# A change to a kernel

A Trainium2 kernel in Tile for eight cores. Each change is traced through the code before it is run; then its result is given, and at the end why.

## The inputs

From the reference program:

~~~python
D_MODEL = 1024
BATCH = 1
SEQ = 512
DEPTH = 1
EPS = 1e-6
N_SUB = 3
D_FF = 2816
CHUNK = 64
HG_HEADS = 4
HG_DK = 128
HG_DV = 128
HG_QK = HG_HEADS * HG_DK
HG_WIDTH = HG_HEADS * HG_DV
GLA_HEADS = 4
GLA_DK = 64
GLA_DV = 128
GLA_K = GLA_HEADS * GLA_DK
GLA_V = GLA_HEADS * GLA_DV
GLA_RANK = 16
GLA_NORMALIZER = 16.0
IN_SPLITS = (HG_QK, HG_QK, HG_WIDTH, HG_WIDTH,
             GLA_K, GLA_K, GLA_V, GLA_V, GLA_RANK,
             D_MODEL, D_MODEL)
IN_WIDTH = sum(IN_SPLITS)
IN_OFFSETS = tuple(int(o) for o in np.cumsum(IN_SPLITS)[:-1])
kernel_name = 'hybrid_hgrn2_gla_macaron_adaln'
_drawn_inputs = setup_float32
def setup_float32(seed: int = 0) -> dict:
    key = jax.random.key(0)
    ks = jax.random.split(key, 20)
    D = D_MODEL
    def w(k, shape, fan_in, s=1.0):
        return jax.random.normal(k, shape, jnp.float32) * (s * fan_in ** -0.5)
    return {
        'x': jax.random.normal(ks[0], (BATCH, SEQ, D), jnp.float32),
        'c': jax.random.normal(ks[1], (BATCH, D), jnp.float32),
        'w_ada': w(ks[2], (DEPTH, D, N_SUB * 3 * D), D, 0.5),
        'b_ada': 0.02 * jax.random.normal(ks[3], (DEPTH, N_SUB * 3 * D), jnp.float32),
        'norm_gains': 1.0 + 0.02 * jax.random.normal(ks[4], (DEPTH, N_SUB, D), jnp.float32),
        'ffn1_w_in': w(ks[5], (DEPTH, D, 2 * D_FF), D),
        'ffn1_w_down': w(ks[6], (DEPTH, D_FF, D), D_FF),
        'w_in_mix': w(ks[7], (DEPTH, D, IN_WIDTH), D),
        'w_gk_up': w(ks[8], (DEPTH, GLA_RANK, GLA_K), GLA_RANK),
        'b_gk_up': 0.1 * jax.random.normal(ks[9], (DEPTH, GLA_K), jnp.float32),
        'lb_logits': 0.5 * jax.random.normal(ks[10], (DEPTH + 1, HG_QK), jnp.float32),
        'hg_norm': 1.0 + 0.02 * jax.random.normal(ks[11], (DEPTH, HG_DV), jnp.float32),
        'gla_norm': 1.0 + 0.02 * jax.random.normal(ks[12], (DEPTH, GLA_DV), jnp.float32),
        'w_up_hg': w(ks[13], (DEPTH, HG_WIDTH, D), HG_WIDTH),
        'w_up_gla': w(ks[14], (DEPTH, GLA_V, D), GLA_V),
        'w_out': w(ks[15], (DEPTH, D, D), D),
        'ffn2_w_in': w(ks[16], (DEPTH, D, 2 * D_FF), D),
        'ffn2_w_down': w(ks[17], (DEPTH, D_FF, D), D_FF),
        'final_norm': 1.0 + 0.02 * jax.random.normal(ks[18], (D,), jnp.float32),
    }
def setup_float32(seed=0):
    import zlib
    import numpy as np
    out = dict(_drawn_inputs(seed))
    spreads = {}
    factors = {'b_ada': 3.137,
     'norm_gains': 8.0,
     'b_gk_up': 8.0,
     'lb_logits': 8.0,
     'hg_norm': 8.0,
     'gla_norm': 8.0,
     'final_norm': 2.906}
    for name, (base, spread) in spreads.items():
        noise = np.random.default_rng([zlib.crc32(name.encode()), seed]).standard_normal(out[name].shape)
        drawn = base * np.exp(spread * noise) if base else spread * noise
        out[name] = __import__('jax').numpy.asarray(drawn.astype(out[name].dtype))
    for name, factor in factors.items():
        out[name] = (out[name] * factor).astype(out[name].dtype)
    return out
def setup_inputs():
    return {k: jnp.asarray(v).astype(jnp.bfloat16) for k, v in setup_float32(0).items()}
~~~

## The kernel

This version passes the check below. Parts that the changes do not touch are left out, as marked.

~~~python
import numpy as np
import ml_dtypes
from concourse import bass, mybir
BF = mybir.dt.bfloat16
F32 = mybir.dt.float32
I32 = mybir.dt.int32
ACT = mybir.ActivationFunctionType
OP = mybir.AluOpType
NC = 8
EPS = 1e-6
LEVELS = (64, 32, 16, 8, 4, 2, 1, 128)
def input_shard_spec():
# ... lines 13 to 33 left out
def _level_masks():
    m = np.zeros((128, 8, 2, 64), np.float32)
    s = np.arange(128)
    for i, l in enumerate(LEVELS[:7]):
# ... lines 38 to 43 left out
def _decay_sums():
    m = np.zeros((128, 10, 128), np.float32)
    s = np.arange(128)
    for i, l in enumerate(LEVELS[:7]):
# ... lines 48 to 55 left out
def kernel(tc, ins, outs):
    nc = tc.nc
    out = outs[0]
    G = [list(range(NC))]
    H = 2
    T = 512 // H
    W = T // NC
    class Ordered:
        def __init__(self, eng):
            self._eng = eng
        def __getattr__(self, name):
            f = getattr(self._eng, name)
            def call(*a, **k):
                r = f(*a, **k)
                return tc.keep_in_program_order(r) if hasattr(r, "ins") else r
            return call
    V, S, PE, GP = Ordered(nc.vector), Ordered(nc.scalar), Ordered(nc.tensor), Ordered(nc.gpsimd)
    SP = Ordered(nc.sync)
    pid = nc.partition_id()
    hi = pid >> 2
    j4 = pid & 3
    core_tab = nc.inline_tensor(_core_table(), name="core_tab")
    mask_tab = nc.inline_tensor(_level_masks().astype(ml_dtypes.bfloat16), name="mask_tab")
    sum_tab = nc.inline_tensor(_decay_sums().astype(ml_dtypes.bfloat16), name="sum_tab")
    eye_tab = nc.inline_tensor(np.eye(128, dtype=np.float32).astype(ml_dtypes.bfloat16), name="eye_tab")
    import contextlib
    with contextlib.ExitStack() as es:
# ... lines 83 to 89 stand in the diff
        m0_all = cp.tile([128, 8, 16], F32, name="m0_all")
        mg_all = cp.tile([128, 8, 8], F32, name="mg_all")
        m1_all = cp.tile([128, 8, 16], F32, name="m1_all")
        m2_all = cp.tile([128, 8, 32], F32, name="m2_all")
        hall = [[cp.tile([128, 8, 8, W], BF, name=f"hall{s}_{h}") for h in range(H)] for s in range(3)]
        red = [[[cp.tile([128, 8, 4, W], BF, name=f"red{s}_{h}_{q}") for q in range(2)] for h in range(H)] for s in range(3)]
        yall = [cp.tile([128, 8, T], BF, name=f"yall{h}") for h in range(H)]
        recvs = [m0_all, mg_all, m1_all, m2_all] + [t for r in hall for t in r] + [t for r in red for a in r for t in a] + yall
        ident = cp.tile([128, 128], BF, name="ident")
        vecA = cp.tile([96, 128], BF, name="vecA")
        vecB = cp.tile([16, 128], BF, name="vecB")
        cT = cp.tile([128, 1], BF, name="cT")
        xin = cp.tile([2 * W, 1024], BF, name="xin")
        ctab = cp.tile([128, 8], F32, name="ctab")
# ... lines 104 to 114 stand in the diff
        V.memset(vecB[:], 0.0)
        GP.dma_start(out=ctab[:], in_=core_tab[bass.ds(pid, 1), :, :].rearrange("o p c -> (o p) c"))
        chain = []
        def needs(d, e):
            tc.add_manual_dep(d.ins, e.ins.name, mybir.DependencyInfo(mybir.DependencyClass.Sync, mybir.DependencyReason.DATA), reason="pace")
        def wload(o, i, depth=2, after=None):
            d = SP.dma_start(out=o, in_=i)
            if after is not None:
                needs(d, after)
            if len(chain) >= depth:
                needs(d, chain[-depth])
            chain.append(d)
# ... lines 127 to 129 left out
        def load_ffn_in(name, w1, depth, pieces=((0, 0), (0, 1), (1, 0), (1, 1)), after=None):
            src = ins[name + "_w_in"][0].rearrange("(k p) n -> p k n", p=128)
            for gu, kk in pieces:
                wload(w1[:, 4 * kk:4 * kk + 4, gu, :], src[:, 4 * kk:4 * kk + 4, bass.ds(pid * 352 + gu * 2816, 352)], depth, after)
        def load_down(name, wd, depth=2):
            src = ins[name + "_w_down"][0]
# ... lines 136 to 141 left out
        mix = ins["w_in_mix"][0].rearrange("(k p) n -> p k n", p=128)
        wq = cp.tile([128, 8, 128], BF, name="wq")
        wf = cp.tile([128, 8, 128], BF, name="wf")
        wv = cp.tile([128, 8, 128], BF, name="wv")
        wg = cp.tile([128, 8, 128], BF, name="wg")
        wr = cp.tile([128, 8, 2, 128], BF, name="wr")
# ... lines 148 to 150 left out
        wout = cp.tile([128, 1024], BF, name="wout")
        def load_rest(after):
            SP.dma_start(out=vecB[0:8, :], in_=ins["final_norm"].rearrange("(k p) -> k p", p=128))
            SP.dma_start(out=vecB[8:10, :], in_=ins["lb_logits"][:, bass.ds(j4 * 128, 128)])
            SP.dma_start(out=vecB[10:11, 0:64], in_=ins["b_gk_up"][:, bass.ds(j4 * 64, 64)])
            SP.dma_start(out=vecB[11:12, :], in_=ins["hg_norm"][:, :])
            SP.dma_start(out=vecB[12:13, :], in_=ins["gla_norm"][:, :])
            SP.dma_start(out=wgku[:], in_=ins["w_gk_up"][0, :, bass.ds(j4 * 64, 64)])
            wload(wada[:, 2048:3072], ins["w_ada"][0, :, 2048:3072], 3, after)
            load_down("ffn1", w1dn, 3)
            wload(wada[:, 3072:5120], ins["w_ada"][0, :, 3072:5120], 3)
# ... lines 162 to 171 left out
            wload(wq[:, :, 0:64], mix[:, :, bass.ds(qo, 64)])
            wload(wq[:, :, 64:128], mix[:, :, bass.ds(q2, 64)])
            halves(wg, go)
            halves(wv, vo)
            wload(msum[:], sum_tab[:, :, :])
            for i in range(2):
                halves(wr[:, :, i, :], pid * 128 + 3600 + 1024 * i)
            for i in range(2):
                wload(wada[:, 5120 + 2048 * i:7168 + 2048 * i], ins["w_ada"][0, :, 5120 + 2048 * i:7168 + 2048 * i])
            wload(lmask[:], mask_tab[:, :, :, :].rearrange("p l g t -> p l (g t)"))
            wload(wup[:, 0:4, :], ins["w_up_hg"][0].rearrange("(h p) n -> p h n", p=128))
            wload(wup[:, 4:8, :], ins["w_up_gla"][0].rearrange("(h p) n -> p h n", p=128))
            wload(wout[:], ins["w_out"][0])
        def load_ffn2():
            w2in = ffn_in_tile("ffn2", wp, offset=0)
            w2dn = wp.tile([128, 3, 1024], BF, name="ffn2_dn", offset=11264)
            load_ffn_in("ffn2", w2in, 2)
            load_down("ffn2", w2dn)
            return w2in, w2dn
        ones_d = cp.tile([128, 128], BF, name="ones_d")
        ones_v = cp.tile([128, 128], BF, name="ones_v")
        epsc = cp.tile([128, 1], F32, name="epsc")
        onec = cp.tile([128, 1], F32, name="onec")
        GP.memset(ones_d[:], 1.0 / 1024)
        GP.memset(ones_v[:], 1.0 / 128)
        V.memset(epsc[:], EPS)
        V.memset(onec[:], 1.0)
        with tc.collective(replica_groups=G, shared_outs=[t[:] for t in recvs], sems=4 + 3 * H + 3 * H * 2 + 2 * H) as cc:
            semi = [0]
            def bcast(o, i, **kw):
                s = cc.sems[semi[0]]
# ... lines 203 to 217 stand in the diff
                    PE.matmul(ps[:], lhsT=ident[:], rhs=src, start=True, stop=True)
            vA = cp.tile([128, 96], F32, name="vA")
            vA8 = cp.tile([128, 72], F32, name="vA8")
            csil = cp.tile([128, 1], BF, name="csil")
            csg = cp.tile([128, 1], F32, name="csg")
            sigmoid(csg[:], cT[:], [128, 1], cp, "c")
            V.tensor_tensor(csil[:], csg[:], cT[:], OP.mult)
            tpA = ptile([128, 96], BF)
            PE.transpose(tpA[:], vecA[:], ident[0:96, 0:96])
            S.activation(vA8[:], tpA[:, 0:72], ACT.Copy, scale=0.125)
            V.tensor_copy(vA[:], tpA[:])
            modt = cp.tile([128, 72], F32, name="modt")
            gsc = cp.tile([128, 3, 8], F32, name="gsc")
            def cond(all_t, lo, n):
                mp = ptile([128, n])
                for j in range(n):
                    PE.matmul(mp[:, j:j + 1], lhsT=wada[:, 128 * (lo + j):128 * (lo + j) + 128], rhs=csil[:], start=True, stop=True)
                ms = cp.tile([128, n], F32, name=f"ms{lo}")
                done = V.tensor_tensor(ms[:], mp[:], vA8[:, lo:lo + n], OP.add)
                bcast(all_t[:], ms[:], repeat="R p j -> S p R j")
                return done
            def cond_sum(all_t, lo, n):
                V.tensor_reduce(out=modt[:, lo:lo + n], in_=all_t[:].rearrange("p r j -> p j r"), axis=mybir.AxisListType.X, op=OP.add)
            def make_gs(s):
                V.scalar_tensor_tensor(gsc[:, s, :], modt[:, 24 * s + 8:24 * s + 16], 1.0, vA[:, 72 + 8 * s:80 + 8 * s], op0=OP.add, op1=OP.mult)
            def half_gate(s):
                V.tensor_scalar(modt[:, 24 * s + 16:24 * s + 24], modt[:, 24 * s + 16:24 * s + 24], 0.5, None, OP.mult)
            load_ffn_in("ffn1", w1in, 2, ((0, 1), (1, 0)), cond(m0_all, 0, 16))
            xt = [cp.tile([128, 8, W], F32, name=f"xt{h}") for h in range(H)]
            tpx = ptile([128, 8, 2 * W], BF)
            for k in range(8):
                PE.transpose(tpx[:, k, :], xin[:, 128 * k:128 * k + 128], ident[0:2 * W, 0:2 * W])
# ... lines 250 to 252 left out
            def rstd_of(ms, n, tag):
                ln = wk.tile([128, n], F32, name="rs_ln" + tag)
                r = wk.tile([128, n], F32, name="rs_r" + tag)
                S.activation(ln[:], ms, ACT.Ln, bias=epsc[:])
                rs_done[0] = S.activation(r[:], ln[:], ACT.Exp, scale=-0.5)
                return r
            def norm_sq(h, src=None):
                sq = wk.tile([128, 8, W], BF, name="nsq")
                S.activation(sq[:], xt[h][:] if src is None else src, ACT.Square)
                return sq
            def norm_ms(sq):
                ms = ptile([128, W])
                for k in range(8):
                    PE.matmul(ms[:], lhsT=ones_d[:], rhs=sq[:, k, :], start=(k == 0), stop=(k == 7))
# ... lines 267 to 269 left out
            def norm_a(s, h):
                t1 = wk.tile([128, 8, W], F32, name="nt1")
                sq = norm_sq(h)
                GP.tensor_tensor(t1[:], xt[h][:], wide(gsc[:, s, :]), OP.mult)
                return t1, sq
            def norm_b(s, h, st):
                t1, sq = st
                r = rstd_of(norm_ms(sq)[:], W, "n")
                t2 = wk.tile([128, 8, W], F32, name="nt2")
                V.tensor_tensor(t2[:], t1[:], r[:].unsqueeze(1).to_broadcast([128, 8, W]), OP.mult)
                hb = wk.tile([128, 8, W], BF, name="nhb")
                V.tensor_tensor(hb[:], t2[:], wide(modt[:, 24 * s:24 * s + 8]), OP.add)
                if s == 1:
                    bcast(hall[s][h][:].rearrange("p a b c -> p (a b c)").rearrange("p (k r c) -> p k r c", k=8, r=8), hb[:], repeat="R p k c -> S p k R c")
                else:
                    bcast(hall[s][h][:], hb[:], repeat="R p k c -> S p R k c")
            def hmov(s, h, k):
                if s == 1:
                    return hall[s][h][:, k, :, :].rearrange("p r c -> p (r c)")
                return hall[s][h][:, :, k, :]
            def first_norms():
                sq = [norm_sq(h, tpx[:, :, h * W:(h + 1) * W]) for h in range(H)]
                cond_sum(m0_all, 0, 16)
                make_gs(0)
                ms = [norm_ms(sq[h]) for h in range(H)]
                warm(9, wada[:, 0:512])
                for h in range(H):
                    t1 = wk.tile([128, 8, W], F32, name="nt1")
                    V.tensor_tensor(t1[:], xt[h][:], wide(gsc[:, 0, :]), OP.mult)
# ... lines 299 to 301 left out
                    t2 = wk.tile([128, 8, W], F32, name="nt2")
                    V.tensor_tensor(t2[:], t1[:], r[:].unsqueeze(1).to_broadcast([128, 8, W]), OP.mult)
                    hb = wk.tile([128, 8, W], BF, name="nhb")
                    last = V.tensor_tensor(hb[:], t2[:], wide(modt[:, 0:8]), OP.add)
                    bcast(hall[0][h][:], hb[:], repeat="R p k c -> S p R k c")
                return last
            SZ = (128, 128, 96)
            def chunk_mm(s, h, w1, m, gu=None):
                z = SZ[m]
                halves = (0, 1) if gu is None else (1,)
                if gu is None:
                    gu = ptile([128, 2, T])
                for i in halves:
                    for k in range(8):
                        PE.matmul(gu[0:z, i, :], lhsT=w1[:, k, i, 128 * m:128 * m + z], rhs=hmov(s, h, k), start=(k == 0), stop=(k == 7))
                return gu
            def chunk_gate(s, h, w1, m):
                gu = ptile([128, 2, T])
                z = SZ[m]
                for k in range(8):
                    PE.matmul(gu[0:z, 0, :], lhsT=w1[:, k, 0, 128 * m:128 * m + z], rhs=hmov(s, h, k), start=(k == 0), stop=(k == 7))
                return gu
            def el1(gu, m):
                z = SZ[m]
# ... lines 326 to 333 stand in the diff
            def ffn_acts():
                return wk.tile([128, 3, T], BF, name="ffa")
            def reduce_send(s, h, mm):
                for q in range(2):
                    snd = wk.tile([128, 8, 4, W], BF, name="snd")
                    for d in range(2):
                        ps = ptile([128, 2, T])
                        for e in range(2):
                            mm(ps[:, e, :], 4 * q + 2 * d + e)
                        for e in range(2):
                            mD = 4 * q + 2 * d + e
                            gate = modt[:, 24 * s + 16 + mD:24 * s + 17 + mD]
                            dst = snd[:, :, 2 * d + e, :]
                            src = ps[:, e, :].rearrange("p (r c) -> p r c", r=8)
                            if e == 0:
                                S.activation(dst, src, ACT.Copy, scale=gate)
                            else:
                                V.tensor_scalar(dst, src, gate, None, OP.mult)
                    bcast(red[s][h][q][:], snd[:], rearrange="R p S k c -> S p R k c")
            def reduce_sum(s, h):
                for q in range(2):
                    ps = ptile([128, 4, W])
                    for r in range(8):
                        PE.matmul(ps[:], lhsT=ident[:], rhs=red[s][h][q][:, r], start=(r == 0), stop=(r == 7))
                    V.tensor_tensor(xt[h][:, 4 * q:4 * q + 4, :], xt[h][:, 4 * q:4 * q + 4, :], ps[:], OP.add)
            def ffn_down(s, h, acts, wd):
                def mm(ps, mD):
                    for m in range(3):
                        PE.matmul(ps, lhsT=wd[0:SZ[m], m, 128 * mD:128 * mD + 128], rhs=acts[0:SZ[m], m, :], start=(m == 0), stop=(m == 2))
                reduce_send(s, h, mm)
            vB = cp.tile([128, 16], F32, name="vB")
            cst = cp.tile([128, 8], F32, name="cst")
            def mix_prep():
                tpB = ptile([128, 128], BF)
                PE.transpose(tpB[:, 0:16], vecB[:], ident[0:16, 0:16])
                V.tensor_copy(vB[:], tpB[:, 0:16])
                d = wk.tile([128, 1], F32, name="lbd")
                e2 = wk.tile([128, 2], F32, name="lbe")
                V.tensor_tensor(d[:], vB[:, 8:9], vB[:, 9:10], OP.subtract)
                V.tensor_scalar(d[:], d[:], 80.0, -80.0, OP.min, OP.max)
                S.activation(e2[:, 0:1], d[:], ACT.Exp, scale=-1.0)
                S.activation(e2[:, 1:2], d[:], ACT.Exp)
                V.tensor_scalar(e2[:], e2[:], 1.0, None, OP.add)
                V.reciprocal(e2[:], e2[:])
                V.tensor_scalar(e2[:, 0:1], e2[:, 0:1], 1e-18, None, OP.max)
                V.tensor_scalar(cst[:, 0:1], e2[:, 0:1], ctab[:, 0:1], None, OP.mult)
                V.tensor_scalar(cst[:, 1:2], cst[:, 0:1], ctab[:, 1:2], None, OP.add)
                V.tensor_scalar(cst[:, 2:3], e2[:, 1:2], ctab[:, 0:1], None, OP.mult)
                V.tensor_scalar(cst[:, 3:4], vB[:, 10:11], ctab[:, 5:6], None, OP.mult)
                V.tensor_scalar(cst[:, 6:7], cst[:, 3:4], 40.0, None, OP.add)
                V.tensor_scalar(cst[:, 4:5], vB[:, 11:12], ctab[:, 0:1], None, OP.mult)
                V.tensor_scalar(cst[:, 5:6], vB[:, 12:13], ctab[:, 1:2], cst[:, 4:5], OP.mult, OP.add)
            lowT = cp.tile([16, 8, 128], BF, name="lowT")
            gku = cp.tile([16, 64], BF, name="gku")
            def mix_low():
                tpl = ptile([16, 8, 128], BF)
                for k in range(8):
                    PE.transpose(tpl[:, k, :], wlow[:, k, :], ident[:])
                S.activation(lowT[:], tpl[:], ACT.Copy)
                V.tensor_scalar(gku[:], wgku[:], ctab[0:16, 1:2], None, OP.mult)
            def mix_fold():
                we = ptile([128, 8, 64])
                for k in range(8):
                    PE.matmul(we[:, k, :], lhsT=lowT[:, k, :], rhs=gku[:], start=True, stop=True)
                GP.tensor_tensor(wf[:], wf[:], ctab[:, 0:1].unsqueeze(2).to_broadcast([128, 8, 128]), OP.mult)
                V.tensor_tensor(wf[:, :, 0:64], wf[:, :, 0:64], we[:], OP.add)
                V.tensor_scalar(sel[:, 0:64], ident[:, 64:128], ctab[:, 1:2], None, OP.mult)
                V.memset(sel[:, 64:128], 0.0)
            sel = cp.tile([128, 128], BF, name="sel")
            vtok = [cp.tile([128, 2, 128], BF, name=f"vtok{h}") for h in range(H)]
            k256 = cp.tile([128, T], BF, name="k256")
            def proj(w, h, o):
                for k in range(8):
                    PE.matmul(o, lhsT=w(k), rhs=hmov(1, h, k), start=(k == 0), stop=(k == 7))
# ... lines 408 to 459 stand in the diff
                    dps = ptile([128, 2, T])
                    for g in range(2):
                        mv = msum[:, 6:9:2, :] if (j == 3 and g == 1) else msum[:, 2 * j:2 * j + 2, :]
                        PE.matmul(dps[:, :, 128 * g:128 * g + 128], lhsT=lat[:, g, :], rhs=mv, start=True, stop=True)
                    S.activation(m.ee[:, 2 * j:2 * j + 2, :], dps[:], ACT.Exp)
                dx = ptile([128, T])
                for g in range(2):
                    both = g == h
                    PE.matmul(dx[:, 128 * g:128 * g + 128], lhsT=lat[:, g, :], rhs=msum[:, 7 + h, :], start=True, stop=not both)
# ... lines 469 to 520 stand in the diff
                    PE.matmul(o[:, 128 * g:128 * g + 128], lhsT=vtok[h][:, g, :], rhs=m.sdm[:, g, :], start=(g == 0), stop=False)
                if h == 1:
# ... lines 523 to 557 stand in the diff
                sq = norm_sq(h)
                GP.tensor_tensor(t1[:], xt[h][:], wide(vB[:, 0:8]), OP.mult)
                return t1, sq
            def final_b(h, st):
                t1, sq = st
                r = rstd_of(norm_ms(sq)[:], W, "n")
                fb = wk.tile([128, 8, W], BF, name="fb")
                V.tensor_tensor(fb[:], t1[:], r[:].unsqueeze(1).to_broadcast([128, 8, W]), OP.mult)
                return fb
            def final_t(h, fb):
                tp = ptile([128, 2, 128], BF)
                for k in range(8):
                    j = k // 2
                    PE.transpose(tp[W * j:W * j + W, k % 2, :], fb[:, k, :], ident[:], tile_position=(0, W * j))
                ob = wk.tile([128, 256], BF, name="ob")
                V.tensor_copy(ob[:], tp[:])
                return ob
            def final_send(h, ob):
                oall = hall[0][h][:].rearrange("p a b c -> p a (b c)")
                bcast(oall, ob[:], repeat="R p c -> S p R c")
            def final_store(h):
                oall = hall[0][h][:].rearrange("p a b c -> p a (b c)")
                for j in range(4):
                    eng = SP if j % 2 == 0 or h == 0 else S
                    eng.dma_start(out=out[0, h * T:(h + 1) * T, 256 * j:256 * j + 256].rearrange("(r t) c -> t r c", t=W),
                                  in_=oall[W * j:W * j + W, :, :])
            last = first_norms()
            load_rest(last)
# ... lines 586 to 599 stand in the diff
            half_gate(0)
# ... lines 601 to 609 stand in the diff
            nA = norm_a(1, 0)
            gu = chunk_gate(0, 1, w1in, 2)
            norm_b(1, 0, nA)
# ... lines 613 to 655 stand in the diff
            nB = norm_a(2, 1)
            gu = chunk_gate(2, 0, w2in, 1)
            norm_b(2, 1, nB)
            el2(e0, aA, 0)
            chunk_mm(2, 0, w2in, 1, gu)
            e1 = el1(gu, 1)
            e2 = el1(chunk_mm(2, 0, w2in, 2), 2)
            el2(e1, aA, 1)
            gu = chunk_mm(2, 1, w2in, 0)
            el2(e2, aA, 2)
            e0 = el1(gu, 0)
            ffn_down(2, 0, aA, w2dn)
            el2(e0, aB, 0)
            e1 = el1(chunk_mm(2, 1, w2in, 1), 1)
            reduce_sum(2, 0)
            fA = final_a(0)
            gu = chunk_gate(2, 1, w2in, 2)
            fb = final_b(0, fA)
            el2(e1, aB, 1)
            chunk_mm(2, 1, w2in, 2, gu)
            e2 = el1(gu, 2)
            ob0 = final_t(0, fb)
            final_send(0, ob0)
            el2(e2, aB, 2)
            ffn_down(2, 1, aB, w2dn)
# ... lines 681 to 686 left out
~~~

## The check

Each version is built for the chip and then run in the instruction-level simulator with its race detector on. The run must end, and the outputs must be finite and agree with the reference within bounds. A version can fail by a data race, a semaphore race, a deadlock, NaN or inf, wrong values, a read of memory that it has not written, or a refusal by the build. The simulator fills memory that was never written with NaN and refuses most reads of bytes that still belong to an earlier tile. Tile gives a tile its slot at its first write; tiles of one tag take their slots in the order in which the code first writes them, while other ready work may be reordered; a deadlock over slots is found when the kernel is built. The race detector takes semaphore waits and drains, with what follows from them, as order. Queue order serves between TensorE's matmuls and transposes, except in the row-tile case below; on another engine it does not order a compute instruction's write after an earlier compute instruction's read, whatever the distance. It also counts as data races, when nothing orders them, two engines on one PSUM bank and 32-partition quadrant, reads included; two matmuls from different row tiles of one tiling mode into one bank and quadrant; and two Pool instructions in which different Q7 cores both read or both write the same 16 partitions, the cores being counted from each operand's start partition. A wait on an engine's compute instruction covers its earlier compute instructions. Most reads of SBUF or PSUM bytes last written under another tensor's name are refused, padding included.

## Change 1, to the kernel above

~~~diff
--- before.py
+++ after.py
@@ -83,7 +83,8 @@
         cp = es.enter_context(tc.sbuf_pool(name="const", bufs=1))
         wk = es.enter_context(tc.sbuf_pool(name="work", bufs=2))
         wp = es.enter_context(tc.sbuf_pool(name="wp", bufs=1))
-        at = es.enter_context(tc.sbuf_pool(name="attn", bufs=1))
+        at = es.enter_context(tc.sbuf_pool(name="attn", bufs=2))
+        a1 = es.enter_context(tc.sbuf_pool(name="attn1", bufs=1))
         pp = es.enter_context(tc.psum_pool(name="ps", bufs=8))
         def ptile(shape, dt=F32):
             return pp.tile(shape, dt, name="bank", tag="bank")
@@ -104,11 +105,11 @@
         lmask = cp.tile([128, 8, 128], BF, name="lmask")
         msum = cp.tile([128, 10, 128], BF, name="msum")
         wada = wp.tile([128, 9216], BF, name="wada", offset=0)
-        S.dma_start(out=cT[:], in_=ins["c"][0, :].rearrange("(p o) -> p o", o=1))
-        SP.dma_start(out=wada[:, 0:2048], in_=ins["w_ada"][0, :, 0:2048])
-        S.dma_start(out=ident[:], in_=eye_tab[:, :])
-        S.dma_start(out=vecA[0:72, :], in_=ins["b_ada"][0, :].rearrange("(j p) -> j p", p=128))
-        S.dma_start(out=vecA[72:96, :], in_=ins["norm_gains"][0].rearrange("s (k p) -> (s k) p", p=128))
+        SP.dma_start(out=cT[:], in_=ins["c"][0, :].rearrange("(p o) -> p o", o=1))
+        S.dma_start(out=wada[:, 0:2048], in_=ins["w_ada"][0, :, 0:2048])
+        SP.dma_start(out=ident[:], in_=eye_tab[:, :])
+        SP.dma_start(out=vecA[0:72, :], in_=ins["b_ada"][0, :].rearrange("(j p) -> j p", p=128))
+        SP.dma_start(out=vecA[72:96, :], in_=ins["norm_gains"][0].rearrange("s (k p) -> (s k) p", p=128))
         S.preload_act_table_set("natural_log_exp_and_others")
         for h in range(H):
             GP.dma_start(out=xin[h * W:(h + 1) * W, :], in_=ins["x"][0, bass.ds(pid * W + h * T, W), :])
@@ -203,15 +204,19 @@
                 semi[0] += 1
                 inc = cc.remote_dma_broadcast_einops(o, i, remote_sem=s, **kw)
                 cc.wait_inc(s, inc, acquire=[o])
+            def clamp(dst, x):
+                V.tensor_scalar(dst, x, -40.0, None, OP.max)
+            def sig_of(dst, c, t):
+                S.activation(t, c, ACT.Exp, scale=-1.0)
+                S.activation(t, t, ACT.Ln, bias=onec[0:t.shape[0]])
+                S.activation(dst, t, ACT.Exp, scale=-1.0)
             def sigmoid(dst, x, shape, pool, tag, z=128, xc=None):
                 cl = pool.tile(shape, F32, name="sgm" + tag)
                 c = cl[0:z]
                 if xc is None:
                     xc = c
-                V.tensor_scalar(xc, x, -40.0, None, OP.max)
-                S.activation(c, xc, ACT.Exp, scale=-1.0)
-                S.activation(c, c, ACT.Ln, bias=onec[0:z])
-                S.activation(dst, c, ACT.Exp, scale=-1.0)
+                clamp(xc, x)
+                sig_of(dst, xc, c)
             def warm(n, src):
                 ps = ptile([128, 512])
                 for i in range(n):
@@ -326,8 +331,9 @@
                 sl = wk.tile([128, T], F32, name="ffs")
                 tt = wk.tile([128, T], F32, name="fft")
                 sigmoid(sl[0:z, :], gu[0:z, 0, :], [128, T], wk, "f", z, tt[0:z])
-                V.tensor_tensor(tt[0:z], tt[0:z], gu[0:z, 1, :], OP.mult)
-                return sl, tt
+                tu = wk.tile([128, T], F32, name="ffu")
+                V.tensor_tensor(tu[0:z], tt[0:z], gu[0:z, 1, :], OP.mult)
+                return sl, tu
             def el2(st, acts, m):
                 z = SZ[m]
                 V.tensor_tensor(acts[0:z, m, :], st[0][0:z, :], st[1][0:z], OP.mult)
@@ -408,52 +414,66 @@
             class St:
                 pass
             def wt(name, dt=F32, shape=(128, T)):
-                return at.tile(list(shape), dt, name=name)
-            def mix_z(h):
-                m = St()
+                pool = a1 if name in ("kl", "qr", "ee", "L", "sig", "lw", "w1", "qe", "sxb") else at
+                return pool.tile(list(shape), dt, name=name)
+            def z_mm(m, h):
                 m.z = ptile([128, T])
                 proj(lambda k: wf[:, k, :], h, m.z[:])
+            def z_el(m, h):
                 m.u, m.w1 = wt("u"), wt("w1")
+                m.E, m.L, m.sig, m.lw = wt("E"), wt("L"), wt("sig"), wt("lw")
                 V.tensor_scalar(m.u[:], m.z[:], cst[:, 3:4], -40.0, OP.add, OP.max)
-                m.E, m.L, m.sig, lw = wt("E"), wt("L"), wt("sig"), wt("lw")
                 S.activation(m.E[:], m.u[:], ACT.Exp, scale=-1.0)
                 S.activation(m.L[:], m.E[:], ACT.Ln, bias=onec[:])
                 S.activation(m.sig[:], m.L[:], ACT.Exp, scale=-1.0)
-                S.activation(lw[:], m.sig[:], ACT.Ln, scale=cst[:, 2:3], bias=cst[:, 1:2])
+                S.activation(m.lw[:], m.sig[:], ACT.Ln, scale=cst[:, 2:3], bias=cst[:, 1:2])
                 V.tensor_scalar(m.w1[:], m.z[:], cst[:, 6:7], 0.0, OP.add, OP.min)
-                m.qg = ptile([128, 2, T])
-                proj(lambda k: wq[:, k, :], h, m.qg[:, 0, :])
-                m.qraw = wt("qraw", BF)
-                V.tensor_copy(m.qraw[:], m.qg[:, 0, :])
+                m.kt = m.E
+                GP.tensor_tensor(m.kt[:], m.E[:], m.sig[:], OP.mult)
+            def q_mm(m, h):
+                m.q = ptile([128, T])
+                proj(lambda k: wq[:, k, :], h, m.q[:])
+            def la_el(m, h):
                 V.tensor_tensor(m.w1[:], m.L[:], m.w1[:], OP.subtract)
+                m.qraw, m.qcl = wt("qraw", BF), wt("qcl")
+                V.tensor_copy(m.qraw[:], m.q[:])
                 m.la = wt("la", BF)
-                V.scalar_tensor_tensor(m.la[:], m.w1[:], ctab[:, 4:5], lw[:], op0=OP.mult, op1=OP.add)
-                m.kt = wt("kt")
-                GP.tensor_tensor(m.kt[:], m.E[:], m.sig[:], OP.mult)
-                proj(lambda k: wg[:, k, :], h, m.qg[:, 1, :])
-                m.qs = wt("qs", F32, (128, 2, T))
-                sigmoid(m.qs[:], m.qg[:], [128, 2, T], at, "q")
-                return m
-            def mix_v(m, h):
-                vps = ptile([128, 2, 128])
+                V.scalar_tensor_tensor(m.la[:], m.w1[:], ctab[:, 4:5], m.lw[:], op0=OP.mult, op1=OP.add)
+                clamp(m.qcl[:], m.q[:])
+            def q_el(m, h):
+                sig_of(m.qcl[:], m.qcl[:], m.u[:])
+            def g_mm(m, h):
+                m.g = ptile([128, T])
+                proj(lambda k: wg[:, k, :], h, m.g[:])
+                m.gr = wt("gr", F32, (128, 3, T))
+            def g_cl(m, h):
+                clamp(m.gr[:, 0, :], m.g[:])
+            def r_mm(m, h):
+                m.r = ptile([128, 2, T])
+                for i in range(2):
+                    proj(lambda k: wr[:, k, i, :], h, m.r[:, i, :])
+            def r_cl(m, h):
+                clamp(m.gr[:, 1:3, :], m.r[:])
+            def g_sig(m, h):
+                m.sg = wt("sg")
+                sig_of(m.sg[:], m.gr[:, 0, :], m.u[:])
+                V.scalar_tensor_tensor(m.sg[:], m.sg[:], cst[:, 5:6], m.gr[:, 0, :], op0=OP.mult, op1=OP.mult)
+            def r_sig(m, h):
+                sig_of(m.gr[:, 1:3, :], m.gr[:, 1:3, :], m.gr[:, 1:3, :])
+            def v_mm(m, h):
+                m.v = ptile([128, 2, 128])
                 for g in range(2):
                     for k in range(8):
-                        PE.matmul(vps[:, g, :], lhsT=hall[1][h][:, k, 4 * g:4 * g + 4, :].rearrange("p r c -> p (r c)"), rhs=wv[:, k, :], start=(k == 0), stop=(k == 7))
-                S.activation(vtok[h][:], vps[:], ACT.Copy)
-            def mix_r(m, h):
-                m.rp = ptile([128, 2, T])
-                for i in range(2):
-                    proj(lambda k: wr[:, k, i, :], h, m.rp[:, i, :])
-            def mix_r_el(m, h):
-                m.rg = wk.tile([128, 2, T], F32, name="rg")
-                sigmoid(m.rg[:], m.rp[:], [128, 2, T], wk, "r")
-            def mix_tr(m, h):
+                        PE.matmul(m.v[:, g, :], lhsT=hall[1][h][:, k, 4 * g:4 * g + 4, :].rearrange("p r c -> p (r c)"), rhs=wv[:, k, :], start=(k == 0), stop=(k == 7))
+            def v_el(m, h):
+                S.activation(vtok[h][:], m.v[:], ACT.Copy)
+            def tr(m, h):
                 tp = ptile([128, 2, 128], BF)
                 for g in range(2):
                     PE.transpose(tp[:, g, :], m.la[:, 128 * g:128 * g + 128], ident[:])
                 m.lat = wt("lat", BF, (128, 2, 128))
                 V.tensor_copy(m.lat[:], tp[:])
-            def mix_dd(m, h):
+            def dd(m, h):
                 lat = m.lat
                 m.ee = wt("ee", BF, (128, 9, T))
                 for j in (2, 3, 0, 1):
@@ -469,52 +489,54 @@
                     if both:
                         PE.matmul(dx[:, 128 * g:128 * g + 128], lhsT=lat[:, 1 - g, :], rhs=msum[:, 9, :], start=False, stop=True)
                 S.activation(m.ee[:, 8, :], dx[:], ACT.Exp)
-            def mix_kq(m, h):
-                kps = ptile([128, T])
-                PE.matmul(kps[:], lhsT=sel[:], rhs=m.qraw[:], start=True, stop=True)
-                m.kb, m.qb, m.sg = wt("kb", BF), wt("qb", BF), wt("sg")
-                V.scalar_tensor_tensor(m.kb[:], m.kt[:], cst[:, 2:3], kps[:], op0=OP.mult, op1=OP.add)
-                V.tensor_scalar(m.qs[:, 0, :], m.qs[:, 0, :], ctab[:, 0:1], ctab[:, 2:3], OP.mult, OP.add)
-                V.tensor_tensor(m.qb[:], m.qs[:, 0, :], m.qg[:, 0, :], OP.mult)
-            def mix_scores(m, h):
-                kl, qr = wt("kl", BF, (128, 8, T)), wt("qr", BF, (128, 8, T))
+            def k_mm(m, h):
+                m.kps = ptile([128, T])
+                PE.matmul(m.kps[:], lhsT=sel[:], rhs=m.qraw[:], start=True, stop=True)
+            def kq_el(m, h):
+                m.kb, m.qb = wt("kb", BF), wt("qb", BF)
+                V.scalar_tensor_tensor(m.kb[:], m.kt[:], cst[:, 2:3], m.kps[:], op0=OP.mult, op1=OP.add)
+                V.tensor_scalar(m.qcl[:], m.qcl[:], ctab[:, 0:1], ctab[:, 2:3], OP.mult, OP.add)
+                V.tensor_tensor(m.qb[:], m.qcl[:], m.q[:], OP.mult)
+                m.kl, m.qr = wt("kl", BF, (128, 8, T)), wt("qr", BF, (128, 8, T))
                 m.sm = wt("sm", BF, (128, 8, 128))
+            def vec(m, half):
                 kbb = m.kb[:].unsqueeze(1).to_broadcast([128, 2, T])
                 qbb = m.qb[:].unsqueeze(1).to_broadcast([128, 2, T])
-                sd = ptile([128, 2, 128])
+                for j in (2 * half, 2 * half + 1):
+                    sl = slice(2 * j, 2 * j + 2)
+                    (GP if j == 0 else V).tensor_tensor(m.qr[:, sl, :], m.ee[:, sl, :], qbb, OP.mult)
+                    V.tensor_tensor(m.kl[:, sl, :], m.ee[:, sl, :], kbb, OP.mult)
+            def sc_mm(m, half):
+                sc = m.sc = ptile([128, 4, 128])
+                for i in range(4 * half, 4 * half + 4):
+                    l = LEVELS[i]
+                    if l == 128:
+                        PE.matmul(sc[:, i % 4, :], lhsT=m.kl[:, i, 0:128], rhs=m.qr[:, i, 128:256], start=True, stop=True)
+                        continue
+                    for g in range(2):
+                        PE.matmul(sc[:, i % 4, 64 * g:64 * g + 64], lhsT=m.kl[:, i, 128 * g:128 * g + 128],
+                                  rhs=m.qr[:, i, 128 * g:128 * g + 128].rearrange("p (n s l) -> p n s l", s=2, l=l)[:, :, 1, :], start=True, stop=True)
+            def mask(m, half):
+                V.tensor_tensor(m.sm[:, 4 * half:4 * half + 4, :], m.sc[:], lmask[:, 4 * half:4 * half + 4, :], OP.mult)
+            def sd_mm(m, h):
+                m.sd = ptile([128, 2, 128])
                 for g in range(2):
-                    PE.matmul(sd[:, g, :], lhsT=m.kb[:, 128 * g:128 * g + 128], rhs=m.qb[:, 128 * g:128 * g + 128], start=True, stop=True)
+                    PE.matmul(m.sd[:, g, :], lhsT=m.kb[:, 128 * g:128 * g + 128], rhs=m.qb[:, 128 * g:128 * g + 128], start=True, stop=True)
+            def sd_el(m, h):
                 m.sdm = wt("sdm", BF, (128, 2, 128))
-                V.tensor_tensor(m.sdm[:], sd[:], ident[:].unsqueeze(1).to_broadcast([128, 2, 128]), OP.mult)
-                for half in (1, 0):
-                    for j in (2 * half, 2 * half + 1):
-                        sl = slice(2 * j, 2 * j + 2)
-                        (GP if j == 0 else V).tensor_tensor(qr[:, sl, :], m.ee[:, sl, :], qbb, OP.mult)
-                        V.tensor_tensor(kl[:, sl, :], m.ee[:, sl, :], kbb, OP.mult)
-                    sc = ptile([128, 4, 128])
-                    for i in range(4 * half, 4 * half + 4):
-                        if LEVELS[i] == 128:
-                            PE.matmul(sc[:, i % 4, :], lhsT=kl[:, i, 0:128], rhs=qr[:, i, 128:256], start=True, stop=True)
-                        else:
-                            l = LEVELS[i]
-                            for g in range(2):
-                                PE.matmul(sc[:, i % 4, 64 * g:64 * g + 64], lhsT=kl[:, i, 128 * g:128 * g + 128],
-                                          rhs=qr[:, i, 128 * g:128 * g + 128].rearrange("p (n s l) -> p n s l", s=2, l=l)[:, :, 1, :], start=True, stop=True)
-                    if half == 1:
-                        if h == 0:
-                            V.tensor_tensor(k256[:], m.kb[:], m.ee[:, 8, :], OP.mult)
-                        else:
-                            qe = wt("qe", BF)
-                            V.tensor_tensor(qe[:], m.ee[:, 8, :], m.qb[:], OP.mult)
-                    V.tensor_tensor(m.sm[:, 4 * half:4 * half + 4, :], sc[:], lmask[:, 4 * half:4 * half + 4, :], OP.mult)
-                if h == 1:
-                    sx = ptile([128, 2, T])
-                    for g in range(2):
-                        PE.matmul(sx[:, g, :], lhsT=k256[:, 128 * g:128 * g + 128], rhs=qe[:], start=True, stop=True)
-                    m.sxb = wt("sxb", BF, (128, 2, T))
-                    S.activation(m.sxb[:], sx[:], ACT.Copy)
-                V.scalar_tensor_tensor(m.sg[:], m.qs[:, 1, :], cst[:, 5:6], m.qg[:, 1, :], op0=OP.mult, op1=OP.mult)
-            def mix_o(m, h):
+                V.tensor_tensor(m.sdm[:], m.sd[:], ident[:].unsqueeze(1).to_broadcast([128, 2, 128]), OP.mult)
+            def far(m, h):
+                if h == 0:
+                    GP.tensor_tensor(k256[:], m.kb[:], m.ee[:, 8, :], OP.mult)
+                    return
+                qe = wt("qe", BF)
+                V.tensor_tensor(qe[:], m.ee[:, 8, :], m.qb[:], OP.mult)
+                sx = ptile([128, 2, T])
+                for g in range(2):
+                    PE.matmul(sx[:, g, :], lhsT=k256[:, 128 * g:128 * g + 128], rhs=qe[:], start=True, stop=True)
+                m.sxb = wt("sxb", BF, (128, 2, T))
+                S.activation(m.sxb[:], sx[:], ACT.Copy)
+            def o_mm(m, h):
                 sm = m.sm
                 o = m.o = ptile([128, T])
                 for g in range(2):
@@ -523,35 +545,34 @@
                     for g in range(2):
                         PE.matmul(o[:], lhsT=vtok[0][:, g, :], rhs=m.sxb[:, g, :], start=False, stop=False)
                 PE.matmul(o[:, 128:256], lhsT=vtok[h][:, 0, :], rhs=sm[:, 7, :], start=False, stop=False)
-                for g in range(2):
-                    og = o[:, 128 * g:128 * g + 128]
-                    for i in (6, 5, 4, 3, 2, 1, 0):
+                for i in (6, 5, 4, 3, 2, 1, 0):
+                    for g in range(2):
+                        og = o[:, 128 * g:128 * g + 128]
                         PE.matmul(og.rearrange("p (n s l) -> p n s l", s=2, l=LEVELS[i])[:, :, 1, :], lhsT=vtok[h][:, g, :],
                                   rhs=sm[:, i, 64 * g:64 * g + 64], start=False, stop=(g == 1 and i == 0))
-            def mix_y(m, h):
-                o, sg = m.o, m.sg
+            def y_el(m, h):
                 sq = wk.tile([128, T], BF, name="osq")
-                S.activation(sq[:], o[:], ACT.Square)
+                S.activation(sq[:], m.o[:], ACT.Square)
                 ms = ptile([128, T])
                 PE.matmul(ms[:], lhsT=ones_v[:], rhs=sq[:], start=True, stop=True)
                 yt = wk.tile([128, T], F32, name="yt")
-                V.tensor_tensor(yt[:], o[:], sg[:], OP.mult)
+                V.tensor_tensor(yt[:], m.o[:], m.sg[:], OP.mult)
                 r = rstd_of(ms[:], T, "y")
                 yb = wk.tile([128, T], BF, name="yb")
                 V.tensor_tensor(yb[:], yt[:], r[:], OP.mult)
                 bcast(yall[h][:], yb[:], repeat="R p t -> S p R t")
-            def mix_out(m, h):
-                rg = m.rg
+            def up_mm(m, h):
                 up = ptile([128, 2, T])
                 for i in range(2):
                     for hd in range(4):
                         PE.matmul(up[:, i, :], lhsT=wup[:, 4 * i + hd, :], rhs=yall[h][:, 4 * i + hd, :], start=(hd == 0), stop=(hd == 3))
                 mg = wk.tile([128, 2, T], F32, name="mg")
-                V.tensor_tensor(mg[:], up[:], rg[:], OP.mult)
-                mb = wk.tile([128, T], BF, name="mb")
-                V.tensor_tensor(mb[:], mg[:, 0, :], mg[:, 1, :], OP.add)
+                V.tensor_tensor(mg[:], up[:], m.gr[:, 1:3, :], OP.mult)
+                m.mb = wk.tile([128, T], BF, name="mb")
+                V.tensor_tensor(m.mb[:], mg[:, 0, :], mg[:, 1, :], OP.add)
+            def out_mm(m, h):
                 def mm(ps, mD):
-                    PE.matmul(ps, lhsT=wout[:, 128 * mD:128 * mD + 128], rhs=mb[:], start=True, stop=True)
+                    PE.matmul(ps, lhsT=wout[:, 128 * mD:128 * mD + 128], rhs=m.mb[:], start=True, stop=True)
                 reduce_send(1, h, mm)
             def final_a(h):
                 t1 = wk.tile([128, 8, W], F32, name="nt1")
@@ -586,14 +607,14 @@
             aA, aB = ffn_acts(), ffn_acts()
             gu = chunk_mm(0, 0, w1in, 0)
             e0 = el1(gu, 0)
-            mix_prep()
             gu = chunk_mm(0, 0, w1in, 1)
+            el2(e0, aA, 0)
             e1 = el1(gu, 1)
-            el2(e0, aA, 0)
             gu = chunk_mm(0, 0, w1in, 2)
             cond(mg_all, 16, 8)
             e2 = el1(gu, 2)
             el2(e1, aA, 1)
+            mix_prep()
             gu = chunk_mm(0, 1, w1in, 0)
             el2(e2, aA, 2)
             cond_sum(mg_all, 16, 8)
@@ -601,9 +622,11 @@
             e0 = el1(gu, 0)
             ffn_down(0, 0, aA, w1dn)
             el2(e0, aB, 0)
+            mix_low()
             gu = chunk_mm(0, 1, w1in, 1)
             cond(m1_all, 24, 16)
             e1 = el1(gu, 1)
+            mix_fold()
             reduce_sum(0, 0)
             cond_sum(m1_all, 24, 16)
             make_gs(1)
@@ -613,43 +636,80 @@
             el2(e1, aB, 1)
             chunk_mm(0, 1, w1in, 2, gu)
             e2 = el1(gu, 2)
-            mix_low()
             el2(e2, aB, 2)
-            mix_fold()
             ffn_down(0, 1, aB, w1dn)
-            mA = mix_z(0)
-            mix_v(mA, 0)
+            A, B = St(), St()
+            z_mm(A, 0)
+            z_el(A, 0)
+            q_mm(A, 0)
+            la_el(A, 0)
+            g_mm(A, 0)
             reduce_sum(0, 1)
             nB = norm_a(1, 1)
-            mix_tr(mA, 0)
+            tr(A, 0)
+            q_el(A, 0)
+            v_mm(A, 0)
             norm_b(1, 1, nB)
-            mix_dd(mA, 0)
-            mix_kq(mA, 0)
-            mix_r(mA, 0)
-            mix_scores(mA, 0)
-            mix_r_el(mA, 0)
+            dd(A, 0)
+            k_mm(A, 0)
+            kq_el(A, 0)
+            v_el(A, 0)
+            g_cl(A, 0)
+            r_mm(A, 0)
+            vec(A, 1)
+            sc_mm(A, 1)
+            mask(A, 1)
+            z_mm(B, 1)
+            vec(A, 0)
+            z_el(B, 1)
+            sc_mm(A, 0)
+            sd_mm(A, 0)
+            far(A, 0)
+            mask(A, 0)
+            sd_el(A, 0)
+            q_mm(B, 1)
+            r_cl(A, 0)
+            g_sig(A, 0)
+            o_mm(A, 0)
+            la_el(B, 1)
+            y_el(A, 0)
+            g_mm(B, 1)
+            tr(B, 1)
+            q_el(B, 1)
+            v_mm(B, 1)
+            dd(B, 1)
+            k_mm(B, 1)
+            kq_el(B, 1)
+            r_sig(A, 0)
+            v_el(B, 1)
+            g_cl(B, 1)
             cond(m2_all, 40, 32)
-            mB = mix_z(1)
-            mix_o(mA, 0)
-            mix_y(mA, 0)
-            mix_v(mB, 1)
-            mix_tr(mB, 1)
-            mix_dd(mB, 1)
+            w2in, w2dn = load_ffn2()
+            up_mm(A, 0)
+            vec(B, 1)
+            sc_mm(B, 1)
             cond_sum(m2_all, 40, 32)
             make_gs(2)
             half_gate(2)
-            w2in, w2dn = load_ffn2()
-            mix_kq(mB, 1)
-            mix_r(mB, 1)
-            mix_out(mA, 0)
-            mix_scores(mB, 1)
-            mix_r_el(mB, 1)
-            mix_o(mB, 1)
-            mix_y(mB, 1)
+            out_mm(A, 0)
+            mask(B, 1)
+            vec(B, 0)
+            sc_mm(B, 0)
+            sd_mm(B, 1)
+            far(B, 1)
+            r_mm(B, 1)
+            mask(B, 0)
+            sd_el(B, 1)
+            r_cl(B, 1)
+            g_sig(B, 1)
+            o_mm(B, 1)
             reduce_sum(1, 0)
             nA = norm_a(2, 0)
+            y_el(B, 1)
             norm_b(2, 0, nA)
-            mix_out(mB, 1)
+            r_sig(B, 1)
+            up_mm(B, 1)
+            out_mm(B, 1)
             aA, aB = ffn_acts(), ffn_acts()
             e0 = el1(chunk_mm(2, 0, w2in, 0), 0)
             reduce_sum(1, 1)
~~~

### Trace

1. Hunks in order.
 - Pools: `at` goes to bufs=2; new pool `a1` has bufs=1.
 - Start-up DMAs: `cT`, `ident`, `vecA` move to SP; the first 2048 columns of `wada` move to the scalar queue.
 - `sigmoid` splits into `clamp` and `sig_of`.
 - `el1`: new tag `ffu` for the product.
 - Mixer: `mix_*` becomes small stages. `E` becomes `kt` in place, `u` is scratch, `gr` holds g and two r gates, and `q`, `g`, `r`, `v`, `z`, `sc`, `sd`, `kps` are separate "bank" tiles.
 - `far` writes `k256` on GpSimd; the `o_mm` loops are swapped.
 - Main sequence: A and B are interleaved; `mix_prep`, `mix_low`, `mix_fold`, `load_ffn2` and `cond(m2_all...)` move.

2. Start-up. `vecA` rows 0:72 and 72:96 are written by two DMAs, and `PE.transpose(tpA[:], vecA[:]...)` reads all 96. `wada[:, 0:2048]` feeds `cond(m0_all, 0, 16)`, columns 0 to 2047. The names and ranges are unchanged, and Tile tracks the accesses whichever queue issues.

3. `sigmoid`: does the split keep the operands? With `xc` absent, `xc = c`, so `sig_of(dst, c, c)` is the old in-place chain. With `tt` given, Exp reads `tt` and writes `cl[0:z]`. The bias `onec[0:t.shape[0]]` has z = 96 or 128 rows, as before.

4. `el1`: `tu` is written and read on `0:z` only. Tag `ffu` has two slots. FFN 1 order: e0, el2(e0), e1, e2, el2(e1), el2(e2), e0. In FFN 2, e1 and e2 are live together and e0 has been consumed. At most two are live, so the slots suffice.

5. Space, per partition.
 - `at`: u 1024, E 1024, qraw 512, qcl 1024, la 512, gr 3072, sg 1024, lat 512, kb 512, qb 512, sm 2048, sdm 512 = 12288, doubled 24576.
 - `a1`: kl 4096, qr 4096, ee 4608, four fp32 4096, qe 512, sxb 1024 = 18432. Together 43008, against 31744 before.
 - `wk`: loses rg and sgmr (2 x 4096), gains ffu (2 x 1024). Net growth: 5120.
 - Printed const tiles, with `wup`, `wlow` and `wgku` taken from their use: collective buffers 59648, tables and vectors 7488, mixer weights 16768, the small rest about 8128; about 92032.
 - `wada` 18432, FFN 1 weights 17408.
 - `wk`: 18752 x 2 = 37504.
 - Sum: 92032 + 35840 + 37504 + 43008 = 208384, against about 208 KiB = 212992, which the Trainium skill's SBUF page gives as usable after the descriptor scratch. About 4.5 KiB remain. Some tile lines are left out, so this is close but shows no overflow.

6. Single-slot `a1` tiles: can B's first write wait on something later? `z_el(B)` writes L, sig, lw, w1; A's last readers are `la_el(A)` and the GpSimd product into `kt`, both earlier. `dd(B)` writes `ee`; A's readers are `vec(A, 1)`, `vec(A, 0)` and `far(A)`, earlier. `vec(B, 1)` writes kl and qr; `sc_mm(A, 0)` is earlier, although the tile() call sits in `kq_el`. qe and sxb exist only for B. Every wait points backwards.

7. PSUM, eight slots; each live range runs from first write to last read.
 - A: q and g live through `reduce_sum(0, 1)`, tr and norm; v makes three; `dd` rotates dps and dx; kps makes four. `kq_el` ends q and kps, `v_el` ends v, `g_cl` ends g.
 - Then r, sc, then z of B: three. z ends at `z_el(B)`; sc and sd with r: three. q(B), r, then o and ms: at most four.
 - B: q, g, v, kps: four. sc from `sc_mm(B, 1)` lasts through `out_mm(A)`, whose four tiles rotate.
 - End: sc, sd, sx, r: four.
 No point reaches eight, so ordered issue closes no slot cycle. `m.sc` is rebound only after `mask(B, 1)`.

8. In-place reuse. `m.kt = m.E`: Ln reads E before the GpSimd product in program order, and Tile orders that write after the read. `q_el` uses `m.u` after Exp has consumed it; `g_sig` uses it after `q_el`. `r_sig` passes the same slice as input, scratch and output: three elementwise instructions, each tracked.

9. Values. qcl becomes sigmoid(q), then scaled and offset by ctab and multiplied by raw `m.q`: the old formula. sg now multiplies by clamped g rather than raw g; this differs only below -40, where the factor is near 4e-18. gr[1:3] is sigmoid(r) by `r_sig` before each `up_mm`: A's comes after `kq_el(B)`, B's directly before. Fine.

10. Operands. kb takes kps alone from PSUM, qb takes q, yt takes o, mg takes up: one PSUM input each on VectorE. GpSimd compute operands, such as E, sig, ee, qb, qr, kb and k256, are SBUF and start at partition 0, so Q7 shares agree.

11. `o_mm`: the first matmul, g=0, has start=True and clears the bank's bits; g=1 finds them clear and overwrites. The Trainium skill's PSUM page describes this idiom. The swap reorders additions only; the last trip is i=0, g=1, where stop is true. In `sc_mm` each slice is a lone start=True matmul, so cleared bits harm nothing.

12. Moved blocks. `mix_prep` precedes `z_el`, the first cst reader. `mix_fold` needs lowT and gku from `mix_low`, which is earlier; both come after `load_rest(last)`, whose wf and wlow loads sit in left-out lines. `z_mm(A)` follows the fold.

13. `load_ffn2`: w2in at 0..11263 and w2dn at 11264..17407 cover wada's 18432 bytes. The last wada reader is `cond(m2_all, 40, 32)`, columns 5120 to 9215, directly before. Does SP then block something that PE needs? Its earlier weight loads are queued ahead, so no. `cond_sum(m2_all...)` precedes `out_mm(A)`, which needs gate columns 40 to 47. The broadcast count is unchanged and `semi` advances in one order on all cores.

14. PSUM sharing: o is read by ScalarE Square and VectorE; Tile serialises a same-bank pair of two engines. m.q is read by VectorE only.

15. Weighing. No fault found. The riskiest new access is B's reuse of single-slot `ee`, with `far(A)` reading it on GpSimd; it is closed because `far(A, 0)` stands before `dd(B, 1)`. The remaining doubt is the space margin in step 5. The forecast is a pass.

Verdict before the run: it passes the check (chance of passing: 83 in 100).

### Result

The version passed the check.

## Why change 1 passed

A near version deadlocked:

~~~text
concourse.bass_interp.DeadlockException: Deadlock detected!
Tile ffn2_in_1091 (needed by I-1093, InstDMACopy from kernel.py::69) is waiting for a slot of tag 'offset=0 bytes=11264 bufs=1 align_bytes=32' of pool 'wp' (bufs=1); live tiles on the bytes of that tag's free slots: wada_148.
Tile u_898 (needed by I-904, InstTensorScalarPtr from kernel.py::69) is waiting for a slot of tag 'u' (without tag= or offset=, a tile's tag is its name) of pool 'attn' (bufs=1); all of that tag's slots are held by u_713.
If the tiles on a line above must be live at the same time, raise bufs= for their tag or give some of them another tag.
[cut]
~~~

From that version to this one:

~~~diff
--- before.py
+++ after.py
@@ -84,5 +84,6 @@
         wk = es.enter_context(tc.sbuf_pool(name="work", bufs=2))
         wp = es.enter_context(tc.sbuf_pool(name="wp", bufs=1))
-        at = es.enter_context(tc.sbuf_pool(name="attn", bufs=1))
+        at = es.enter_context(tc.sbuf_pool(name="attn", bufs=2))
+        a1 = es.enter_context(tc.sbuf_pool(name="attn1", bufs=1))
         pp = es.enter_context(tc.psum_pool(name="ps", bufs=8))
         def ptile(shape, dt=F32):
@@ -414,5 +415,6 @@
                 pass
             def wt(name, dt=F32, shape=(128, T)):
-                return at.tile(list(shape), dt, name=name)
+                pool = a1 if name in ("kl", "qr", "ee", "L", "sig", "lw", "w1", "qe", "sxb") else at
+                return pool.tile(list(shape), dt, name=name)
             def z_mm(m, h):
                 m.z = ptile([128, T])
@@ -427,5 +429,5 @@
                 S.activation(m.lw[:], m.sig[:], ACT.Ln, scale=cst[:, 2:3], bias=cst[:, 1:2])
                 V.tensor_scalar(m.w1[:], m.z[:], cst[:, 6:7], 0.0, OP.add, OP.min)
-                m.kt = wt("kt")
+                m.kt = m.E
                 GP.tensor_tensor(m.kt[:], m.E[:], m.sig[:], OP.mult)
             def q_mm(m, h):
~~~

The easy place to break is the scratch `u`. `z_el(B, 1)` opens with `V.tensor_scalar(m.u[:], m.z[:], ...)`, yet A's `u` is still needed by the later `g_sig(A, 0)`, whose `sig_of(m.sg[:], m.gr[:, 0, :], m.u[:])` writes and reads it.

With one slot, B's first write waits for A's release. A's release waits for `g_sig(A, 0)`, which `S`, kept in program order, issues after B's `S.activation(m.E[:], m.u[:], ...)`, and that needs B's `u`. This is a cycle.

The message shows it: "Tile u_898 (needed by I-904, InstTensorScalarPtr ...)" waits while u_713 holds all slots of 'u'. Only `z_el` makes a `u`, first for A and then for B, so u_713 is A's. The line on `ffn2_in_1091` fits as a consequence: `wada` is held until `cond(m2_all, 40, 32)`, which comes later.

`at = es.enter_context(tc.sbuf_pool(name="attn", bufs=2))` gives A and B a slot each. `gr` needs it too: `g_cl(B, 1)` writes before `up_mm(A, 0)` reads A's gates (that tag alone at one slot: not run). The names sent to `a1` keep one slot because A's last use of each precedes B's first write, as with `far(A, 0)` before `dd(B, 1)`, or, for `qe` and `sxb`, because they exist only for B. The rule, that a tile takes its slot at first write and waits for a holder, comes from Tile and the message.

On a chip. No chip run of this version is shown, and a pass in the simulator leaves that open.

The trace in hindsight. Step 6 is right as far as it goes: it cleared the single-slot `a1` tags correctly. No step says that `u` or `gr` needs both slots; step 8 says "`g_sig` uses it after `q_el`" without noting that `z_el(B, 1)` comes between, so the real danger closes only through the bufs=2 noted in steps 1 and 5.

Step 12 is false: "`z_el`, the first cst reader"; `mix_prep` itself already reads `cst[:, 0:1]`. Step 13 is false: the two tiles "cover wada's 18432 bytes"; they end at 17407, so 17408 bytes.

Steps 5 and 12 lean on left-out tile and load lines. Step 5's 208384 recounts from its assumed shapes, and the pass settles that the space fits. The pass also bears out step 7's claim that no cycle over PSUM slots closes.

To carry over. When the stages of two sequence halves are interleaved on in-order engines, check for each pool tag whether the second half's first write comes before the first half's last use, scratch reuse included; where that last use also waits behind that write, or behind work that needs it, raise bufs= for the tag or give some of its tiles another tag.
